# A change to a kernel

A Trainium2 kernel in raw Bass for eight cores. Each change is traced through the code before it is run; then its result is given, and at the end why.

## The inputs

From the reference program:

~~~python
D_MODEL = 1024
BATCH = 2
SEQ = 8192
DEPTH = 4
N_MIXERS = 3
CONF_CONV_WIDTH = 31
POOL_WINDOWS = (2, 4, 8, 16)
POOL_GROUPS = len(POOL_WINDOWS)
POOL_GROUP_DIM = D_MODEL // POOL_GROUPS
SHORT_CONV_WIDTH = 3
FFN_CONV_WIDTH = 3
D_FF = 2816
RMS_EPS = 1e-6
LN_EPS = 1e-5
N_A = (DEPTH + N_MIXERS - 1) // N_MIXERS
N_B = (DEPTH + N_MIXERS - 2) // N_MIXERS
N_C = (DEPTH + N_MIXERS - 3) // N_MIXERS
def setup_inputs(seed: int = 0) -> dict:
    key = jax.random.key(seed)
    ks = iter(jax.random.split(key, 40))
    d, f = D_MODEL, D_FF
    def nrm(shape, scale):
        return scale * jax.random.normal(next(ks), shape, jnp.float32)
    def gain(shape):
        return 1.0 + nrm(shape, 0.05)
    return {
        "x": nrm((BATCH, SEQ, d), 1.0),
        "c": nrm((BATCH, d), 1.0),
        "mod_w": nrm((DEPTH, d, 6 * d), 0.5 * d ** -0.5),
        "mod_b": nrm((DEPTH, 6 * d), 0.02),
        "norm_pre_mix": gain((DEPTH, d)),
        "norm_post_mix": gain((DEPTH, d)),
        "norm_pre_ffn": gain((DEPTH, d)),
        "norm_post_ffn": gain((DEPTH, d)),
        "a_pw1_w": nrm((N_A, d, 2 * d), d ** -0.5),
        "a_pw1_b": nrm((N_A, 2 * d), 0.02),
        "a_dw_w": nrm((N_A, CONF_CONV_WIDTH, d), CONF_CONV_WIDTH ** -0.5),
        "a_dw_b": nrm((N_A, d), 0.02),
        "a_ln_g": gain((N_A, d)),
        "a_ln_b": nrm((N_A, d), 0.02),
        "a_pw2_w": nrm((N_A, d, d), d ** -0.5),
        "a_pw2_b": nrm((N_A, d), 0.02),
        "b_group_w": nrm((N_B, POOL_GROUPS, POOL_GROUP_DIM, POOL_GROUP_DIM), POOL_GROUP_DIM ** -0.5),
        "b_group_b": nrm((N_B, d), 0.02),
        "b_scale": gain((N_B, d)),
        "c_in_w": nrm((N_C, d, 3 * d), d ** -0.5),
        "c_conv_w": nrm((N_C, SHORT_CONV_WIDTH, d), SHORT_CONV_WIDTH ** -0.5),
        "c_out_w": nrm((N_C, d, d), d ** -0.5),
        "f_up_w": nrm((DEPTH, d, 2 * f), d ** -0.5),
        "f_dw_w": nrm((DEPTH, FFN_CONV_WIDTH, 2 * f), FFN_CONV_WIDTH ** -0.5),
        "f_dw_b": nrm((DEPTH, 2 * f), 0.02),
        "f_down_w": nrm((DEPTH, f, d), f ** -0.5),
    }
~~~

## The kernel

This version passes the check below. Parts that the changes do not touch are left out, as marked.

~~~python
import numpy as np
import concourse.bass as bass
import concourse.mybir as mybir
from concourse.bass_utils import run_bass_kernel_spmd
F32 = mybir.dt.float32
BF16 = mybir.dt.bfloat16
AF = mybir.ActivationFunctionType
ALU = mybir.AluOpType
D = 1024
KC = 8
FF = 2816
NPAIR = 22
DEPTH = 4
# ... lines 14 to 16 left out
H = 86
TOK = 2048
T = TOK + H
CB = (0, 710, 1422, 2134)
NB = 3
STAGE = "AFBFCFAF"
OLO = (30, 32, 48, 50, 52, 54, 84, 86)
ILO = (0,) + OLO[:-1]
# ... lines 25 to 36 stand in the diff
def out_rng(S, b):
    return (OLO[S] if b == 0 else CB[b], CB[b + 1])
def in_rng(S, b):
    return (ILO[S] if b == 0 else CB[b], CB[b + 1])
def out_w(S, b):
    lo, hi = out_rng(S, b)
    return hi - lo
def in_w(S, b):
    lo, hi = in_rng(S, b)
    return hi - lo
# ... lines 47 to 54 left out
        for nm in ("npm", "nqm", "npf", "nqf"):
# ... lines 56 to 69 left out
VOFF, NV = _vec_layout()
# ... lines 71 to 75 left out
def bumps(st):
# ... lines 77 to 121 left out
    if k == "mfin":
        return {"ml": 2}
    return {}
def needs(st):
# ... lines 126 to 139 stand in the diff
    if k in ("dn", "pw2", "co", "grp"):
        return [((st, 0), "P", 1), (("y", S, b, j), "M", 2), (("sq", "y", S, b, j), "M", 1)]
# ... lines 142 to 148 stand in the diff
            r.append((("Sb", S, b), "M", 1))
        return r
    if k == "lst":
        return [((st, 0), "P", 1), (("q", S, b), "P", 1), (("nmr", S, b), "M", 2)]
    if k == "lna":
        return [((st, "n"), "N", 1), (("v", S, b, j), "M", 1)]
    if k == "bgl":
        return [("bgw", "M", 3)]
    if k == "bp":
        r = [((st, "n"), "N", 1), (("hB", b, j), "M", 2), (("TA", b, j), "M", 2)]
        if j >= 2:
            r.append((("TB", b, j), "M", 2))
        return r
    if k == "bf":
        return [(("pd", b, j), "M", 1)]
    if k == "cin":
# ... lines 165 to 175 stand in the diff
        return [((st, "n"),) + v("xu"), (("y", S, b, j),) + v("nm")]
    if k == "pre":
        return [((st, "n"),) + v("h")]
# ... lines 179 to 221 left out
def chain():
    L = []
    def add(st, cost, gap=0, after=()):
        L.append((st, cost, gap, tuple(after)))
    def root(fl, S, b, after=()):
# ... lines 227 to 229 left out
    def last_y(S, b):
        return ({"A": "pw2", "B": "grp", "C": "co", "F": "dn"}[STAGE[S]], S, b, KC - 1)
    def post(S, b):
# ... lines 233 to 239 stand in the diff
        after = [("mfin", layer(S), 0 if S % 2 == 0 else 2)]
        q = HUSE.index((S, b))
        if q >= 2:
            after.append(LASTH[HUSE[q - 2]])
# ... lines 244 to 250 stand in the diff
        add(("rc", "l", S, b, 0), 2.4, 1)
        add(("rc", "l", S, b, 1), 2.4)
        add(("lnr", S, b), 0.9)
        for kc in range(KC):
# ... lines 255 to 269 left out
        for kc in range(KC):
# ... lines 271 to 273 left out
    for S in range(8):
# ... lines 275 to 287 left out
HUSE = [(S, b) for S in range(8) if STAGE[S] != "B" for b in range(NB)]
LASTH = {(S, b): {"A": ("pw1", S, b, KC - 1), "C": ("cin", S, b, KC - 1), "F": ("up", S, b, NPAIR - 1)}[STAGE[S]]
         for S, b in HUSE}
def products():
    L = []
    for S in range(8):
        if STAGE[S] == "F":
            L += [("up", S, b, j) for b in range(NB) for j in range(NPAIR)]
        elif STAGE[S] == "C":
# ... lines 297 to 307 stand in the diff
    for S in range(8):
        for b in range(NB):
            if STAGE[S] == "F":
                L.append((("up", S, b, NPAIR - 1), 2, [("dn", S, b, m) for m in range(KC)]))
            elif STAGE[S] == "C":
                L.append((("cin", S, b, KC - 1), 2, [("co", S, b, m) for m in range(KC)]))
# ... lines 314 to 323 stand in the diff
        self.steps = []
        self.before = {}
# ... lines 326 to 332 stand in the diff
    def find(self, kind, n):
        f = self.free[kind]
        best = None
        for a in range(0, len(f) - n + 1, 2 if n == 2 else 1):
            if any(f[a + q] is None for q in range(n)):
# ... lines 338 to 344 stand in the diff
    def opens(self, st):
        done = []
        for name, kind, n in needs(st):
            a = self.find(kind, n)
            if a is None:
                for k2, a2, n2, old in done:
                    self.free[k2][a2:a2 + n2] = old
                return False
# ... lines 353 to 359 stand in the diff
    def emit(self, st):
        if not self.opens(st):
            return False
        self.before[st] = dict(self.total)
# ... lines 364 to 374 stand in the diff
    fg = products()
    wait_late = late()
    ready = []
    mods = []
# ... lines 379 to 388 stand in the diff
            if a[0] == "mfin":
# ... lines 390 to 395 stand in the diff
        return force or (state["budget"] > 0 and p.now - state["last"] >= gap)
    def bg_step():
        st, cost, gap, after = bg[0]
        if not p.emit(st):
            return False
        bg.pop(0)
        state["budget"] -= cost
        state["last"] = p.now
        return True
# ... lines 405 to 431 stand in the diff
                wait_late.remove(e)
    def force(st):
        while st not in p.when:
            if bg and bg_ok(True) and bg_step():
                continue
            if ready:
                product(ready.pop(0))
                continue
            for e in list(wait_late):
                if e[0] in p.when:
                    ready.extend(e[2])
                    wait_late.remove(e)
# ... lines 444 to 450 stand in the diff
            continue
        st = fg.pop(0)
        if st[0] in ("up", "pw1", "cin") and st[3] == 0:
# ... lines 454 to 461 stand in the diff
            product(ready.pop(0))
        force(e[0])
# ... lines 464 to 466 left out
    while bg or ready:
        if ready:
# ... lines 469 to 489 stand in the diff
        k = st[0]
        if k in ("ini", "post") and "sq" in bumps(st):
            ends.setdefault(("sum", "x", st[1], st[2]), []).append(val(st, "sq"))
        elif k in ("dn", "pw2", "grp", "co"):
            ends.setdefault(("sum", "y", st[1], st[2]), []).append(val(st, "sq"))
    return ends
SQ_END = square_ends()
def weight_uses():
# ... lines 498 to 506 stand in the diff
        elif k == "dn":
            for a in range(2):
# ... lines 509 to 518 left out
        elif k in ("pw2", "co"):
            nm, sem, ix = ("aw2", "p2", (s,)) if k == "pw2" else ("cwout", "co", ())
            if st[3] % 2 == 0:
                uses.append([st, None, [(nm, ix + (st[3] + q,), 0, 1024, q * 1024) for q in range(2)]])
            else:
# ... lines 524 to 531 stand in the diff
    return uses, of
WUSE, WOF = weight_uses()
WDMAS = []
# ... lines 535 to 544 left out
        self.sems = sems
        self.seen = {}
    def wait_ge(self, name, v):
        if v > self.seen.get(name, 0):
            self.seen[name] = v
            self.e.wait_ge(self.sems[name], v)
def build_program():
    nc = bass.Bass("TRN2", target_bir_lowering=False, dynamic_dma_scratch_size=4096)
    dram = {}
    def din(name, shape):
        dram[name] = nc.dram_tensor(name, list(shape), F32, kind="ExternalInput").ap()
        return dram[name]
    xin = din("xin", [128, KC, T])
# ... lines 558 to 560 left out
    din("awc", [2, KC, 128, 1024])
    din("aw2", [2, KC, 128, 1024])
# ... lines 563 to 569 stand in the diff
    invc_d = din("invc", [128, 64])
    out_d = nc.dram_tensor("out", [128, KC, TOK], F32, kind="ExternalOutput").ap()
    glud = nc.dram_tensor("glud", [2, KC, 128, DCOLS], BF16).ap()
    ctx = []
    def sb(name, shape, dt):
        g = nc.sbuf_tensor(name, list(shape), dt)
        t = g.__enter__()
# ... lines 577 to 583 stand in the diff
    nb_ = [sb(f"nb{i}", [128, 712], F32) for i in range(2)]
    sd = sb("sd", [128, 712], F32)
    vecs = sb("vecs_sb", [128, NV], F32)
# ... lines 587 to 593 left out
    maskt = sb("maskt", [128, H], F32)
    invct = sb("invct", [128, 64], F32)
    hist = sb("hist", [128, KC, 16], F32)
    ps = []
    for i in range(4):
        g = nc.psum_tensor(f"ps{i}", [128, 2, 512], F32)
        ps.append(g.__enter__())
# ... lines 601 to 607 stand in the diff
        ctx.append(g)
    def V(name, i):
        o = VOFF[name] + i
        return vecs[:, o:o + 1]
# ... lines 612 to 620 stand in the diff
    def two(ap):
        return ap.rearrange("p (b n) -> p b n", b=2)
    def cols(S, b):
        lo, hi = out_rng(S, b)
        return slice(lo, hi)
    def icols(S, b):
        lo, hi = in_rng(S, b)
# ... lines 628 to 631 left out
    def scale_of(S, kc):
        o = 0 if S % 2 == 0 else 16
        return lvec[:, layer(S), o + kc:o + kc + 1]
# ... lines 635 to 642 stand in the diff
    block = blk.__enter__()
    @block.sync
# ... lines 645 to 661 stand in the diff
                z = 1 if b == 0 else 0
                e.wait_ge("gl", val(st, "gl"))
                e.wait_ge("gk", val(st, "gk"))
                if u >= GRING:
# ... lines 666 to 686 stand in the diff
                e.wait_ge("xu", val(st, "xu"))
                sync.dma_start(out=out_d[:, kc, lo - H:hi - H], in_=xres[:, kc, lo:hi]).then_inc(sems["od"], 16)
        e.wait_ge("od", 16 * NB * KC)
    @block.gpsimd
    def _(pool):
        e = Eng(pool, sems)
        def free(name):
            for nm, v in place[name][1]:
                e.wait_ge(nm, v)
        for st in STEPS:
            for k in W_AT.get(st, ()):
                if k >= WRING:
                    e.wait_ge(*WUSE[k - WRING][1])
                for name, ix, o, n, at in WUSE[k][2]:
# ... lines 701 to 711 stand in the diff
                w = out_w(S, b)
                e.wait_ge("sil", val(st, "sil"))
                e.wait_ge("c2", val(st, "c2"))
                free(("g", S, b, j))
                pool.tensor_tensor(out=b16u(("g", S, b, j))[:, 0:w], in0=tb[place[st, "g"][0]][:, 0:w],
                                   in1=tb[place[st, "v"][0]][:, 0:w], op=ALU.mult).then_inc(sems["gm"], 1)
            elif k == "post":
# ... lines 719 to 722 left out
                pool.tensor_tensor(out=xs, in0=xs, in1=nb_[place[st, "n"][0]][:, 0:w], op=ALU.add).then_inc(
                    sems["xu"], 1)
            elif k == "conv" and st[3] > 0:
# ... lines 726 to 728 left out
                e.wait_ge("u2", val(st, "u2"))
# ... lines 730 to 738 left out
                pool.tensor_tensor(out=acc, in0=first, in1=f32u(("u2", S, b, m))[:, 0:w], op=ALU.add).then_inc(
                    sems["ls"], 1)
# ... lines 741 to 770 left out
    def _(pe):
        e = Eng(pe, sems)
        def free(name):
            for nm, v in place[name][1]:
                e.wait_ge(nm, v)
        def weight(st, a=0):
# ... lines 777 to 784 left out
        for st in STEPS:
            k = st[0]
            if k == "sum":
                _, fl, S, b = st
                n = (out_w(S, b) if S >= 0 else in_w(0, b)) // 2
                last = SQ_END[st]
                free((st, 0))
                for kc in range(KC):
                    e.wait_ge("sq", last[kc])
                    sq = b16u(("sq", fl, S, b, kc))
                    for q in range(2):
                        ins = pe.matmul(P((st, 0))[:, q, 0:n], lhsT=onesm[:, :], rhs=sq[:, q * n:(q + 1) * n],
                                        start=kc == 0, stop=kc == KC - 1)
                ins.then_inc(sems["st"], 1)
            elif k == "up":
                _, S, b, j = st
                n = out_w(S, b) // 2
                ho = hoff(S, b)
                have_h(S, b)
                wt = weight(st)
                for half in range(2):
                    free((st, half))
                    for kc in range(KC):
# ... lines 808 to 814 stand in the diff
                _, S, b, m = st
                n = out_w(S, b) // 2
                free((st, 0))
                for j in range(NPAIR):
                    wt = weight(st, j // 11)
                    e.wait_ge("gm", val(("up", S, b, j), "gm"))
                    g = b16u(("g", S, b, j))
                    for q in range(2):
                        ins = pe.matmul(P((st, 0))[:, q, 0:n], lhsT=wt[:, (j % 11) * 128:(j % 11 + 1) * 128],
                                        rhs=g[:, q * n:(q + 1) * n], start=j == 0, stop=j == NPAIR - 1)
                ins.then_inc(sems["dn"], 1)
            elif k == "pw1":
# ... lines 827 to 829 left out
                wt = weight(st)
                for half in (1, 0):
                    free((st, half))
                    for kc in range(KC):
# ... lines 834 to 840 stand in the diff
                _, S, b, m = st
# ... lines 842 to 848 stand in the diff
                    for q in range(2):
                        for s in range(4):
                            o = (kk * 4 + s) * 32
                            ins = pe.matmul(P((st, 0))[32 * s:32 * s + 32, q, 0:n], lhsT=wt[:, o:o + 32],
                                            rhs=G[:, s, 4 * kk + q * n:4 * kk + q * n + n],
                                            start=kk == 0, stop=kk == 7, tile_position=(0, 32 * s))
                ins.then_inc(sems["cv"], 1)
            elif k == "lst":
# ... lines 857 to 859 left out
                e.wait_ge("ls", val(("conv", S, b, KC - 1), "ls"))
                for q in range(2):
                    ins = pe.matmul(P((st, 0))[:, q, 0:n], lhsT=onesm[:, :],
                                    rhs=b16u(("Sb", S, b))[:, q * n:(q + 1) * n], start=True, stop=True)
                ins.then_inc(sems["st"], 1)
                free(("q", S, b))
                for m in range(KC):
                    e.wait_ge("lq", val(("conv", S, b, m), "lq"))
                    for q in range(2):
                        ins = pe.matmul(P(("q", S, b))[:, q, 0:n], lhsT=onesm[:, :],
                                        rhs=b16u(("lq", S, b, m))[:, q * n:(q + 1) * n], start=m == 0,
                                        stop=m == KC - 1)
                ins.then_inc(sems["st"], 1)
            elif k in ("pw2", "co"):
                _, S, b, m = st
                n = out_w(S, b) // 2
                wt = weight(st)
                wo = (m % 2) * 1024
                free((st, 0))
                for kc in range(KC):
                    if k == "pw2":
                        e.wait_ge("lh", val(("lna", S, b, kc), "lh"))
                        src = b16u(("v", S, b, kc))
                    else:
                        e.wait_ge("cr", val(("cin", S, b, kc), "cr"))
                        src = b16u(("r", S, b, kc))
                    for q in range(2):
                        ins = pe.matmul(P((st, 0))[:, q, 0:n], lhsT=wt[:, wo + kc * 128:wo + (kc + 1) * 128],
                                        rhs=src[:, q * n:(q + 1) * n], start=kc == 0, stop=kc == KC - 1)
                ins.then_inc(sems["p2" if k == "pw2" else "co"], 1)
            elif k == "grp":
# ... lines 891 to 893 left out
                e.wait_ge("dbg", 16)
                free((st, 0))
                for kk in range(2):
                    e.wait_ge("pd", val(("bf", 2, b, 2 * g + kk), "pd"))
                    o = g * 512 + kk * 256 + (m % 2) * 128
                    for q in range(2):
                        ins = pe.matmul(P((st, 0))[:, q, 0:n], lhsT=b16u("bgw", 3)[:, o:o + 128],
                                        rhs=b16u(("pd", b, 2 * g + kk))[:, q * n:(q + 1) * n], start=kk == 0,
                                        stop=kk == 1)
                ins.then_inc(sems["gr"], 1)
            elif k == "cin":
                _, S, b, m = st
                n = out_w(S, b) // 2
                ho = hoff(S, b)
# ... lines 908 to 910 left out
                for u in range(3):
                    free((st, u))
                    for kc in range(KC):
                        wt = weight(st, kc // 4)
# ... lines 915 to 921 stand in the diff
    def _(act):
        e = Eng(act, sems)
        def free(name):
            for nm, v in place[name][1]:
                e.wait_ge(nm, v)
        e.wait_ge("dcv", 16)
        act.activation(out=cb[:], in_=cb[:], func=AF.Silu, bias=0.0, scale=1.0).then_inc(sems["cs"], 1)
        e.wait_ge("dvec", 16)
        e.wait_ge("kn", 1)
        for st in STEPS:
# ... lines 932 to 946 left out
            elif k == "post" and st[1] < 7:
# ... lines 948 to 951 left out
                act.activation(out=b16u(sq)[:, 0:out_w(S, b)], in_=xres[:, kc, cols(S, b)],
                               func=AF.Square).then_inc(sems["sq"], 1)
# ... lines 954 to 971 stand in the diff
                i = layer(S)
                n = out_w(S, b) // 2
                fdw, fdb = VOFF[f"fdw{i}"], VOFF[f"fdb{i}"]
                for half, nm in ((0, "g"), (1, "v")):
                    ch = half * NPAIR + j
                    t = tb[place[st, nm][0]]
                    e.wait_ge("up", val(st, "up", half + 1))
                    free((st, nm))
                    act.activation(out=two(t[:, 0:2 * n]), in_=P((st, half))[:, :, 2:n + 2], func=AF.Identity,
                                   scale=vecs[:, fdw + 88 + ch: fdw + 89 + ch],
                                   bias=vecs[:, fdb + ch: fdb + ch + 1]).then_inc(sems["tap"], 1)
# ... lines 983 to 986 left out
            elif k in ("dn", "co"):
# ... lines 988 to 992 left out
                act.copy(out=two(f32u(y)[:, 0:2 * n]), in_=P((st, 0))[:, :, 0:n]).then_inc(sems["ya"], 1)
                free(sq)
                act.activation(out=two(b16u(sq)[:, 0:2 * n]), in_=P((st, 0))[:, :, 0:n], func=AF.Square).then_inc(
# ... lines 996 to 1026 left out
                               func=AF.Identity, bias=bi, scale=1.0).then_inc(sems["u2"], 1)
                free(("lq", S, b, m))
                act.activation(out=two(b16u(("lq", S, b, m))[:, 0:2 * n]), in_=P((st, 0))[:, :, 0:n],
                               func=AF.Square, bias=bi, scale=1.0).then_inc(sems["lq"], 1)
# ... lines 1031 to 1069 left out
            elif k == "cin":
# ... lines 1071 to 1073 left out
                e.wait_ge("ci", val(st, "ci", 1))
                free((st, "v"))
                act.copy(out=two(tv[:, 0:2 * n + 4]), in_=P((st, 0))[:, :, 0:n + 2]).then_inc(sems["cvv"], 1)
# ... lines 1077 to 1081 left out
    def _(dve):
        e = Eng(dve, sems)
        def free(name):
            for nm, v in place[name][1]:
                e.wait_ge(nm, v)
# ... lines 1087 to 1089 left out
        e.wait_ge("dvec", 16)
        o1, o2 = VOFF["bgb"], VOFF["bsc"]
        dve.tensor_tensor(out=bgb2[:, :], in0=vecs[:, o1:o1 + KC], in1=vecs[:, o2:o2 + KC], op=ALU.mult).then_inc(
            sems["kn"], 1)
        for st in STEPS:
# ... lines 1095 to 1104 stand in the diff
                _, i, part = st
                a, b = PARTS[part]
                mb = VOFF[f"modb{i}"]
                e.wait_ge("mt", BEFORE[st]["mt"])
                dve.tensor_tensor(out=modT[:, i, a:b], in0=modT[:, i, a:b], in1=vecs[:, mb + a:mb + b],
                                  op=ALU.add).then_inc(sems["ml"], 1)
                e.wait_ge("ml", val(st, "ml", 1))
                if part % 2 == 0:
                    w = VOFF[f"np{'m' if part == 0 else 'f'}{i}"]
                    dve.scalar_tensor_tensor(out=lvec[:, i, 8 * part:8 * part + 8], in0=modT[:, i, a + 8:b],
                                             scalar=1.0, in1=vecs[:, w:w + 8], op0=ALU.add,
                                             op1=ALU.mult).then_inc(sems["ml"], 1)
                else:
                    w = VOFF[f"nq{'m' if part == 1 else 'f'}{i}"]
                    dve.tensor_tensor(out=lvec[:, i, 8 * part:8 * part + 8], in0=modT[:, i, a:b],
                                      in1=vecs[:, w:w + 8], op=ALU.mult).then_inc(sems["ml"], 1)
            elif k == "rc":
# ... lines 1122 to 1126 left out
                dve.reciprocal(out=sd[:, c0:c1], in_=sd[:, c0:c1]).then_inc(sems["rc"], 1)
            elif k == "post":
                _, S, b, kc = st
                w = out_w(S, b)
                e.wait_ge("ml", val(("mfin", layer(S), 1 if S % 2 == 0 else 3), "ml"))
                e.wait_ge("rc", val(("rc", "y", S, b, 1), "rc"))
                last = {"A": "pw2", "B": "grp", "C": "co", "F": "dn"}[STAGE[S]]
                e.wait_ge("ya", val((last, S, b, kc), "ya"))
                free((st, "n"))
                dve.scalar_tensor_tensor(out=nb_[place[st, "n"][0]][:, 0:w], in0=f32u(("y", S, b, kc))[:, 0:w],
                                         scalar=gate_of(S, kc), in1=sd[:, 0:w], op0=ALU.mult,
                                         op1=ALU.mult).then_inc(sems["nm"], 1)
            elif k in ("pre", "bp"):
                _, S, b, kc = st
                w = in_w(S, b)
                e.wait_ge("rc", val(("rc", "x", S - 1, b, 1), "rc"))
                free((st, "n"))
                dve.tensor_tensor(out=nb_[place[st, "n"][0]][:, 0:w], in0=xres[:, kc, icols(S, b)], in1=sd[:, 0:w],
                                  op=ALU.mult).then_inc(sems["nm"], 1)
                if k == "bp" and b == 0:
                    hd = f32u(("hB", b, kc))[:, 16:16 + H - ILO[2]]
                    e.wait_ge("dmask", 16)
                    e.wait_ge("h", val(st, "h"))
                    dve.tensor_tensor(out=hd, in0=hd, in1=maskt[:, ILO[2]:H], op=ALU.mult).then_inc(sems["mk"], 1)
# ... lines 1151 to 1161 stand in the diff
                n = out_w(S, b) // 2
                for half, nm in ((0, "g"), (1, "v")):
# ... lines 1164 to 1167 left out
                    dve.scalar_tensor_tensor(out=t, in0=pp[:, :, 1:n + 1],
                                             scalar=vecs[:, fdw + 44 + ch: fdw + 45 + ch], in1=t, op0=ALU.mult,
                                             op1=ALU.add).then_inc(sems["c1"], 1)
                    e.wait_ge("c1", val(st, "c1", half + 1))
                    dve.scalar_tensor_tensor(out=t, in0=pp[:, :, 0:n], scalar=vecs[:, fdw + ch: fdw + ch + 1], in1=t,
                                             op0=ALU.mult, op1=ALU.add).then_inc(sems["c2"], 1)
            elif k == "pw1":
                _, S, b, m = st
                n = in_w(S, b) // 2
                gl = b16u(("gl", S, b, m))
                e.wait_ge("pw", val(st, "pw", 2))
# ... lines 1179 to 1182 left out
                dve.scalar_tensor_tensor(out=two(gl[:, 2:2 + 2 * n]), in0=P((st, 0))[:, :, 0:n],
                                         scalar=V(f"ab1{S // 6}", m), in1=two(tb[place[st, "s"][0]][:, 0:2 * n]),
                                         op0=ALU.add, op1=ALU.mult).then_inc(sems["gl"], 1)
                if b == 0:
                    lo = ILO[S]
# ... lines 1188 to 1191 left out
            elif k == "lvr":
                _, S, b = st
                n = out_w(S, b) // 2
                lst = ("lst", S, b)
# ... lines 1196 to 1215 left out
                dve.tensor_tensor(out=nt, in0=f32u(("u2", S, b, kc))[:, 0:w], in1=sd[:, 0:w], op=ALU.mult).then_inc(
                    sems["nm"], 1)
# ... lines 1218 to 1274 left out
    up = np.asarray(inp["f_up_w"], f).reshape(DEPTH, KC, 128, 2, NPAIR, 128)
    sh["wup"] = np.ascontiguousarray(up.transpose(0, 4, 2, 1, 3, 5)).reshape(DEPTH, NPAIR, 128, 2048)
    dn = np.asarray(inp["f_down_w"], f).reshape(DEPTH, NPAIR, 128, KC, 128)
# ... lines 1278 to 1289 left out
    ci = np.asarray(inp["c_in_w"], f)[0].reshape(KC, 128, 3, KC, 128)
    sh["cwin"] = np.ascontiguousarray(ci.transpose(3, 1, 0, 2, 4)).reshape(KC, 128, 3072)
    co = np.asarray(inp["c_out_w"], f)[0].reshape(KC, 128, KC, 128)
# ... lines 1293 to 1329 left out
    mask = np.ones((128, H), f)
# ... lines 1331 to 1339 left out
    xin = np.ascontiguousarray(rows.T.reshape(KC, 128, T).transpose(1, 0, 2))
# ... lines 1341 to 1361 left out
~~~

## The check

Each version is built for the chip and then run in the instruction-level simulator with its race detector on. The run must end, and the outputs must be finite and agree with the reference within bounds. A version can fail by a data race, a semaphore race, a deadlock, NaN or inf, wrong values, a read of memory that it has not written, or a refusal by the build. The simulator fills memory that was never written with NaN and refuses most reads of bytes that still belong to an earlier tile. The race detector takes semaphore waits and drains, with what follows from them, as order. Queue order serves between TensorE's matmuls and transposes, except in the row-tile case below; on another engine it does not order a compute instruction's write after an earlier compute instruction's read, whatever the distance. It also counts as data races, when nothing orders them, two engines on one PSUM bank and 32-partition quadrant, reads included; two matmuls from different row tiles of one tiling mode into one bank and quadrant; and two Pool instructions in which different Q7 cores both read or both write the same 16 partitions, the cores being counted from each operand's start partition. A wait on an engine's compute instruction covers its earlier compute instructions. Most reads of SBUF or PSUM bytes last written under another tensor's name are refused, padding included.

## Change 1, to the kernel above

~~~diff
--- before.py
+++ after.py
@@ -25,12 +25,12 @@
 RMS_EPS = 1e-6
 LN_EPS = 1e-5
 UW = 370
-UNITS = 57
+UNITS = 72
 WRING = 4
 WDEPTH = 3
 TW = 716
-HW = 4 + 712
 GRING = 4
+MRING = 8
 DCOLS = T + 2
 def layer(S):
     return S // 2
@@ -126,14 +126,16 @@
     k, S, b, j = (tuple(st) + (None, None, None))[:4]
     if k == "ini":
         return [(("sq", "x", -1, b, j), "M", 1)]
-    if k in ("sum", "post", "pre", "lst", "lvr", "lna", "bp", "bf"):
-        pass
+    if k == "mld":
+        return [(("mod", S, b), "M", 3)]
+    if k == "gld":
+        return [(("G", S, b, j), "M", 4)]
     if k == "sum":
         return [((st, 0), "P", 1)]
     if k == "post":
         return [((st, "n"), "N", 1)] + ([(("sq", "x", S, b, j), "M", 1)] if S < 7 else [])
     if k == "pre":
-        return [((st, "n"), "N", 1)]
+        return [((st, "n"), "N", 1), (("h", S, b, j), "M", 1)]
     if k == "up":
         return [((st, 0), "P", 1), ((st, 1), "P", 1), ((st, "g"), "T", 1), ((st, "v"), "T", 1),
                 (("g", S, b, j), "M", 1)]
@@ -142,7 +144,7 @@
     if k == "pw1":
         return [((st, 0), "P", 1), ((st, 1), "P", 1), ((st, "s"), "T", 1), (("gl", S, b, j), "M", 1)]
     if k == "conv":
-        r = [((st, 0), "P", 1), (("G", S, b, j), "M", 4), (("u2", S, b, j), "M", 2), (("lq", S, b, j), "M", 1)]
+        r = [((st, 0), "P", 1), (("u2", S, b, j), "M", 2), (("lq", S, b, j), "M", 1)]
         if j == 1:
             r.append((("S", S, b), "M", 2))
         if j == KC - 1:
@@ -165,11 +167,12 @@
         return [((st, 0), "P", 1), ((st, 1), "P", 1), ((st, 2), "P", 1), ((st, "v"), "T", 1), ((st, "z"), "T", 1),
                 ((st, "t"), "T", 1), (("r", S, b, j), "M", 1)]
     return []
-NGL = [0]
 def closes(st, at):
     k, S, b, j = (tuple(st) + (None, None, None))[:4]
     def v(sem, q=None):
         return sem, at[sem] + (bumps(st)[sem] if q is None else q)
+    if k == "mod":
+        return [(("mod", S, b),) + v("mt")]
     if k == "sum":
         return [((st, 0),) + v("sd")] + [(("sq", S, b, j, kc),) + v("st") for kc in range(KC)]
     if k == "post":
@@ -233,7 +236,7 @@
         root("y", S, b, [last_y(S, b)])
         for kc in range(KC):
             after = [("mfin", layer(S), 1 if S % 2 == 0 else 3)] if kc == 0 else []
-            add(("post", S, b, kc), 1.0, 0, after)
+            add(("post", S, b, kc), 1.5, 0, after)
         if S < 7:
             root("x", S, b)
     def pre(S, b):
@@ -244,7 +247,7 @@
         for kc in range(KC):
             add(("pre", S, b, kc), 0.95, 0, after)
         if b == 0:
-            add(("mask", S, b), 0.8, 1)
+            add(("mask", S, b), 1.8, 1)
     def norm_a(S, b):
         add(("lst", S, b), 0.3, 1, [("conv", S, b, KC - 1)])
         add(("lvr", S, b), 1.8, 1)
@@ -297,11 +300,15 @@
             L += [("cin", S, b, m) for b in range(NB) for m in range(KC)]
         elif STAGE[S] == "A":
             L += [("pw1", S, 0, m) for m in range(KC)]
+            L += [("gld", S, 0, 0), ("gld", S, 0, 1)]
             for m in range(KC):
-                L += [("pw1", S, 1, m), ("conv", S, 0, m)]
-            L += [("pw1", S, 2, m) for m in range(KC)]
-            L += [("conv", S, 1, m) for m in range(KC)]
-            L += [("conv", S, 2, m) for m in range(KC)]
+                L += [("pw1", S, 1, m)] + ([("gld", S, 0, m + 2)] if m < KC - 2 else []) + [("conv", S, 0, m)]
+            L += [("pw1", S, 2, m) for m in range(KC - 2)] + [("gld", S, 1, 0), ("pw1", S, 2, KC - 2)]
+            L += [("gld", S, 1, 1), ("pw1", S, 2, KC - 1)]
+            rest = [(b, m) for b in (1, 2) for m in range(KC)]
+            for q, (b, m) in enumerate(rest):
+                L += [("gld", S) + rest[q + 2]] if q + 2 < len(rest) else []
+                L.append(("conv", S, b, m))
     return L
 def late():
     L = []
@@ -314,10 +321,11 @@
             elif STAGE[S] == "A":
                 L.append((("lna", S, b, KC - 1), 1, [("pw2", S, b, m) for m in range(KC)]))
     return L
-CREDIT = {"up": 1.2, "dn": 5.0, "pw1": 3.6, "conv": 2.5, "pw2": 2.2, "cin": 3.0, "co": 2.2}
-MODS_PER = {"up": 1, "dn": 2, "pw1": 1, "conv": 1, "pw2": 1, "cin": 1, "co": 1}
+CREDIT = {"up": 1.15, "dn": 5.5, "pw1": 3.6, "conv": 3.0, "pw2": 2.2, "cin": 3.0, "co": 2.2}
+MODS_PER = {"up": 0.25, "dn": 1.0, "pw1": 0.6, "conv": 0.6, "pw2": 0.5, "cin": 0.9, "co": 0.5}
 CAP = 6.0
 POOLED = {(1, 1): 0, (1, 2): 1, (3, 0): 2}
+SPARE = 5
 PARTS = ((0, 16), (16, 24), (24, 40), (40, 48))
 class Plan:
     def __init__(self):
@@ -326,7 +334,8 @@
         self.total = dict.fromkeys(SEMS, 0)
         self.when = {}
         self.now = 0
-        self.free = {"P": [(0, None)] * 4, "T": [(0, None)] * 4, "N": [(0, None)] * 2, "M": [(0, None)] * UNITS}
+        self.free = {"P": [(0, ())] * 4, "T": [(0, ())] * 4, "N": [(0, ())] * 2, "M": [(0, ())] * UNITS}
+        self.hend = {}
         self.place = {}
         self.held = {}
         self.peak = 0
@@ -338,7 +347,7 @@
                 continue
             last = max(f[a + q][0] for q in range(n))
             lone = n == 1 and kind == "M" and a ^ 1 < len(f) and f[a ^ 1] is not None
-            key = (lone, last)
+            key = (last,) if kind != "M" else (lone, a) if n == 1 else (-a,)
             if best is None or key < best[0]:
                 best = (key, a)
         return None if best is None else best[1]
@@ -353,7 +362,7 @@
             old = self.free[kind][a:a + n]
             done.append((kind, a, n, old))
             self.free[kind][a:a + n] = [None] * n
-            self.place[name] = (a, tuple(dict.fromkeys(o[1] for o in old if o[1] is not None)))
+            self.place[name] = (a, tuple(dict.fromkeys(x for o in old for x in o[1])))
             self.held[name] = (kind, a, n)
         self.peak = max(self.peak, sum(x is None for x in self.free["M"]))
         return True
@@ -364,11 +373,29 @@
         self.steps.append(st)
         self.when[st] = self.now
         for name, sem, value in closes(st, self.total):
-            kind, a, n = self.held.pop(name)
-            self.free[kind][a:a + n] = [(len(self.steps), (sem, value))] * n
+            self.give(name, ((sem, value),))
+        k = st[0]
+        if k in ("up", "pw1", "cin") and LASTH[st[1], st[2]] == st:
+            sem = {"up": "up", "pw1": "pw", "cin": "ci"}[k]
+            hb = st[1], st[2]
+            self.hend[hb] = (sem, self.total[sem] + bumps(st)[sem])
+            for kc in range(KC):
+                nxt = ("pre", st[1], st[2] + 1, kc)
+                if k == "pw1" or st[2] == NB - 1:
+                    self.give(("h",) + hb + (kc,), (self.hend[hb],))
+                elif nxt in self.when:
+                    self.give(("h",) + hb + (kc,), (self.hend[hb], ("h", self.before[nxt]["h"] + 1)))
+        if k == "pre" and st[2] > 0 and STAGE[st[1]] != "A" and (st[1], st[2] - 1) in self.hend:
+            hb = st[1], st[2] - 1
+            self.give(("h",) + hb + (st[3],), (self.hend[hb], ("h", self.total["h"] + 1)))
         for s, n in bumps(st).items():
             self.total[s] += n
         return True
+    def give(self, name, pairs):
+        kind, a, n = self.held.pop(name)
+        self.free[kind][a:a + n] = [(len(self.steps), pairs)] * n
+    def room(self):
+        return sum(x is not None for x in self.free["M"])
 def make_plan():
     p = Plan()
     bg = chain()
@@ -379,10 +406,26 @@
     for i in range(DEPTH):
         for part, (a, b) in enumerate(PARTS):
             mods += [("mod", i, t) for t in range(a, b)] + [("mfin", i, part)]
-    state = {"budget": 0.0, "last": -9}
+    loads = [("mld",) + m[1:] for m in mods if m[0] == "mod"]
+    state = {"budget": 0.0, "last": -9, "mods": 0.0}
+    def flying():
+        return sum(1 for m in p.held if m[0] == "mod")
+    def load(most, spare):
+        while loads and flying() < most and p.room() >= 3 + spare:
+            if not p.emit(loads[0]):
+                return
+            loads.pop(0)
+    def mod_next():
+        m = mods.pop(0)
+        if m[0] == "mod":
+            if ("mld",) + m[1:] not in p.when:
+                assert loads[0] == ("mld",) + m[1:] and p.emit(loads.pop(0)), m
+            state["budget"] -= 1.25
+        p.emit(m)
     def mod_to(st):
         while st not in p.when:
-            assert p.emit(mods.pop(0))
+            load(4, SPARE)
+            mod_next()
     def bg_ok(force):
         st, cost, gap, after = bg[0]
         for a in after:
@@ -390,6 +433,8 @@
                 if force or state["budget"] > 3:
                     mod_to(a)
             if a not in p.when:
+                if a in LASTH.values() and force:
+                    continue
                 return False
             if not force and a[0] != "mfin" and p.now - p.when[a] < 1:
                 return False
@@ -405,27 +450,37 @@
     def product(st):
         if st[0] == "dn" and st[3] == 0:
             q = POOLED.get((st[1], st[2]))
-            while q is not None and ("post", 2, q, KC - 1) not in p.when:
-                assert bg_ok(True) and bg_step(), ("stuck", st, bg[0])
-        want = 3 + sum(n for _, kind, n in needs(st) if kind == "M")
-        while sum(x is not None for x in p.free["M"]) < want and bg and bg_ok(True) and bg_step():
-            pass
-        while not p.emit(st):
+            while q is not None and ("sum", "y", 2, q) not in p.when:
+                if not (bg_ok(True) and bg_step()):
+                    assert flying(), ("stuck", st, bg[0])
+                    mod_next()
+        want = SPARE + sum(n for _, kind, n in needs(st) if kind == "M")
+        while p.room() < want or not p.emit(st):
             if bg and bg_ok(True) and bg_step():
                 continue
+            if mods and flying():
+                mod_next()
+                continue
+            if p.emit(st):
+                break
             raise AssertionError(("no room", st, bg[0], sorted(map(str, p.held))))
+        if st[0] == "gld":
+            return
         p.now += 1
-        state["budget"] = min(CAP, state["budget"] + CREDIT[st[0]])
-        nm = 0
+        more = 1.1 if st[0] == "up" and (st[1], st[2]) in POOLED else 0.0
+        state["budget"] = min(CAP, state["budget"] + CREDIT[st[0]] + more)
+        state["mods"] = min(2.0, state["mods"] + MODS_PER[st[0]])
         while bg and bg_ok(False):
             if not bg_step():
                 break
-        while mods and nm < MODS_PER[st[0]] and (state["budget"] > 1.0 or st[0] in ("pw1", "conv", "pw2")):
-            m = mods.pop(0)
-            p.emit(m)
-            if m[0] == "mod":
-                state["budget"] -= 1.25
-                nm += 1
+        while mods and state["mods"] >= 1.0 and state["budget"] > -4:
+            if mods[0][0] == "mod":
+                at = p.when.get(("mld",) + mods[0][1:])
+                if at is None or p.now - at < 2:
+                    break
+                state["mods"] -= 1.0
+            mod_next()
+        load(3, 12)
         for e in list(wait_late):
             if e[0] in p.when and p.now - p.when[e[0]] > e[1]:
                 ready.extend(e[2])
@@ -444,7 +499,14 @@
                     break
             else:
                 raise AssertionError(("stuck", st, bg[0]))
-    mod_to(("mfin", 0, 0))
+    p.emit(("ldx", 0))
+    load(MRING, 0)
+    while ("mfin", 0, 0) not in p.when:
+        mod_next()
+        load(MRING, 0)
+        if flying() < MRING - 2 and ("ldx", 1) not in p.when:
+            p.emit(("ldx", 1))
+    p.emit(("ldx", 2))
     while fg or ready:
         if ready:
             product(ready.pop(0))
@@ -454,8 +516,6 @@
             force(("mask", st[1], 0) if st[2] == 0 else ("pre", st[1], st[2], KC - 1))
             if STAGE[st[1]] == "F" and st[2] == 0 and STAGE[st[1] - 1] == "A":
                 force(("pw2", st[1] - 1, 1, KC - 1))
-        if st[0] == "up" and st[2:] == (0, 20) and STAGE[st[1] - 1] == "A":
-            force(("pw2", st[1] - 1, 2, KC - 1))
         product(st)
     for e in list(wait_late):
         while ready:
@@ -469,21 +529,16 @@
             product(ready.pop(0))
         else:
             assert bg_ok(True) and bg_step(), bg[0]
-    while mods:
-        p.emit(mods.pop(0))
+    assert not mods
     return p
 PLAN = make_plan()
 STEPS = PLAN.steps
 BEFORE = PLAN.before
-HIX = {hb: q for q, hb in enumerate(HUSE)}
+MLDS = [s[1:] for s in STEPS if s[0] == "mld"]
 GLUS = [s for s in STEPS if s[0] == "pw1"]
 CONVS = [s for s in STEPS if s[0] == "conv"]
 def val(st, sem, q=None):
     return BEFORE[st][sem] + (bumps(st).get(sem, 0) if q is None else q)
-def LASTH_SEM(hb):
-    st = LASTH[hb]
-    sem = {"up": "up", "pw1": "pw", "cin": "ci"}[st[0]]
-    return sem, val(st, sem)
 def square_ends():
     ends = {}
     for st in STEPS:
@@ -498,9 +553,9 @@
     uses, of = [], {}
     for st in STEPS:
         k = st[0]
-        if k in ("sum", "rc"):
+        if k not in ("up", "dn", "pw1", "conv", "cin", "pw2", "co"):
             continue
-        i = st[1] if k == "mod" else layer(st[1])
+        i = layer(st[1])
         s = i // 3
         if k == "up":
             uses.append([st, ("up", val(st, "up")), [("wup", (i, st[3]), 0, 2048, 0)]])
@@ -524,8 +579,6 @@
                 uses[of[(k, st[1], st[2], st[3] - 1), 0]][1] = (sem, val(st, sem))
                 of[st, 0] = of[(k, st[1], st[2], st[3] - 1), 0]
                 continue
-        elif k == "mod":
-            uses.append([st, ("mt", val(st, "mt")), [("modw", (i, st[2]), 0, 1024, 0)]])
         else:
             continue
         of.setdefault((st, 0), len(uses) - 1)
@@ -563,7 +616,7 @@
     din("cwin", [KC, 128, 3072])
     din("cwout", [KC, 128, 1024])
     bgw = din("bgw", [128, 2048])
-    din("modw", [DEPTH, 48, 128, 1024])
+    modw = din("modw", [DEPTH, 48, 128, 1024])
     vecs_d = din("vecs", [128, NV])
     cvec_d = din("cvec", [128, D])
     mask_d = din("mask", [128, H])
@@ -577,7 +630,6 @@
         ctx.append(g)
         return t
     xres = sb("xres", [128, KC, T], F32)
-    hb = [sb(f"hb{i}", [128, KC, HW], BF16) for i in range(2)]
     arena = sb("arena", [128, UNITS * UW], F32)
     wsl = [sb(f"wslot{i}", [128, 2048], BF16) for i in range(WRING)]
     tb = [sb(f"tb{i}", [128, TW], F32) for i in range(4)]
@@ -601,7 +653,8 @@
         ctx.append(g)
     sems = {}
     names = list(SEMS) + [f"w{i}" for i in range(WRING)] + [f"gw{i}" for i in range(GRING)]
-    names += ["gr0", "gr1", "x0", "x1", "x2", "dvec", "dcv", "dmask", "dinv", "dbg", "od"]
+    names += [f"gl{i}" for i in range(GRING)] + [f"md{i}" for i in range(MRING)]
+    names += ["x0", "x1", "x2", "dvec", "dcv", "dmask", "dinv", "dbg", "od"]
     for nm in names:
         g = nc.semaphore("s_" + nm)
         sems[nm] = g.__enter__()
@@ -612,9 +665,9 @@
     place = PLAN.place
     def P(name):
         return ps[place[name][0]]
-    def f32u(name):
+    def f32u(name, n=2):
         a = place[name][0]
-        return arena[:, a * UW:(a + 2) * UW]
+        return arena[:, a * UW:(a + n) * UW]
     def b16u(name, n=1):
         a = place[name][0]
         return arena[:, a * UW:(a + n) * UW].bitcast(BF16)
@@ -635,8 +688,8 @@
     def shift_of(S, kc):
         o = 0 if S % 2 == 0 else 24
         return modT[:, layer(S), o + kc:o + kc + 1]
-    def hbuf(S, b):
-        return hb[HIX[S, b] % 2]
+    def hbuf(S, b, kc):
+        return b16u(("h", S, b, kc))
     def hoff(S, b):
         return 4 + out_rng(S, b)[0] - 2 - in_rng(S, b)[0]
     blk = nc.Block()
@@ -645,17 +698,27 @@
     def _(sync):
         e = Eng(sync, sems)
         sync.dma_start(out=cb[:], in_=cvec_d).then_inc(sems["dcv"], 16)
-        for b in range(NB):
-            for q in range(2):
-                sync.dma_start(out=xres[:, 4 * q:4 * q + 4, CB[b]:CB[b + 1]],
-                               in_=xin[:, 4 * q:4 * q + 4, CB[b]:CB[b + 1]]).then_inc(sems[f"x{b}"], 16)
-            if b == 0:
-                sync.dma_start(out=vecs[:], in_=vecs_d).then_inc(sems["dvec"], 16)
-                sync.dma_start(out=maskt[:], in_=mask_d).then_inc(sems["dmask"], 16)
-                sync.dma_start(out=invct[:], in_=invc_d).then_inc(sems["dinv"], 16)
         for st in STEPS:
             k = st[0]
-            if k == "pw1":
+            if k == "ldx":
+                b = st[1]
+                for q in range(2):
+                    sync.dma_start(out=xres[:, 4 * q:4 * q + 4, CB[b]:CB[b + 1]],
+                                   in_=xin[:, 4 * q:4 * q + 4, CB[b]:CB[b + 1]]).then_inc(sems[f"x{b}"], 16)
+                if b == 0:
+                    sync.dma_start(out=vecs[:], in_=vecs_d).then_inc(sems["dvec"], 16)
+                    sync.dma_start(out=maskt[:], in_=mask_d).then_inc(sems["dmask"], 16)
+                    sync.dma_start(out=invct[:], in_=invc_d).then_inc(sems["dinv"], 16)
+            elif k == "mld":
+                _, i, t = st
+                q = MLDS.index((i, t))
+                if q >= MRING:
+                    e.wait_ge("mt", q - MRING + 1)
+                for nm, v in place["mod", i, t][1]:
+                    e.wait_ge(nm, v)
+                sync.dma_start(out=f32u(("mod", i, t), 3)[:, 0:D], in_=modw[i, t]).then_inc(
+                    sems[f"md{q % MRING}"], 16)
+            elif k == "pw1":
                 _, S, b, m = st
                 u = GLUS.index(st)
                 lo, hi = in_rng(S, b)
@@ -666,21 +729,22 @@
                     e.wait_ge(f"gw{u % GRING}", 16 * (u // GRING))
                 sync.dma_start(out=glud[S // 6, m][:, 1 + lo - z:1 + hi],
                                in_=b16u(("gl", S, b, m))[:, 2 - z:2 + hi - lo]).then_inc(sems[f"gw{u % GRING}"], 16)
-            elif k == "conv":
-                _, S, b, m = st
-                c = CONVS.index(st)
+            elif k == "gld":
+                _, S, b, m = st
+                c = CONVS.index(("conv", S, b, m))
                 u = GLUS.index(("pw1", S, b, m))
                 lo = out_rng(S, b)[0]
                 wid = out_w(S, b) + 28
                 e.wait_ge(f"gw{u % GRING}", 16 * (u // GRING + 1))
-                if c >= 2:
-                    e.wait_ge(f"gr{c % 2}", 64 * (c // 2))
+                if c >= GRING:
+                    e.wait_ge(f"gl{c % GRING}", 64 * (c // GRING))
                 for nm, v in place["G", S, b, m][1]:
                     e.wait_ge(nm, v)
                 G = b16u(("G", S, b, m), 4).rearrange("p (q i) -> p q i", q=4)
                 for s in range(4):
                     src = glud[S // 6, m][:, lo - 30 + s:lo - 30 + s + wid].rearrange("(q c) i -> c q i", q=4)
-                    sync.dma_start(out=G[32 * s:32 * s + 32, :, 0:wid], in_=src).then_inc(sems[f"gr{c % 2}"], 16)
+                    sync.dma_start(out=G[32 * s:32 * s + 32, :, 0:wid], in_=src).then_inc(
+                        sems[f"gl{c % GRING}"], 16)
             elif k == "post" and st[1] == 7:
                 _, S, b, kc = st
                 lo, hi = out_rng(S, b)
@@ -701,11 +765,8 @@
                     src = dram[name]
                     for q in ix:
                         src = src[q]
-                    if name == "modw":
-                        dst = wsl[k % WRING][:, :].bitcast(F32)
-                    else:
-                        dst = wsl[k % WRING][:, at:at + n]
-                    pool.dma_start(out=dst, in_=src[:, o:o + n]).then_inc(sems[f"w{k % WRING}"], 16)
+                    pool.dma_start(out=wsl[k % WRING][:, at:at + n], in_=src[:, o:o + n]).then_inc(
+                        sems[f"w{k % WRING}"], 16)
             k = st[0]
             if k == "up":
                 _, S, b, j = st
@@ -808,7 +869,7 @@
                         for q in range(2):
                             ins = pe.matmul(P((st, half))[:, q, 0:n + 2],
                                             lhsT=wt[:, kc * 256 + half * 128: kc * 256 + half * 128 + 128],
-                                            rhs=hbuf(S, b)[:, kc, ho + q * n:ho + q * n + n + 2],
+                                            rhs=hbuf(S, b, kc)[:, ho + q * n:ho + q * n + n + 2],
                                             start=kc == 0, stop=kc == KC - 1)
                     ins.then_inc(sems["up"], 1)
             elif k == "dn":
@@ -834,7 +895,7 @@
                         for q in range(2):
                             ins = pe.matmul(P((st, half))[:, q, 0:n],
                                             lhsT=wt[:, kc * 256 + half * 128: kc * 256 + half * 128 + 128],
-                                            rhs=hbuf(S, b)[:, kc, 4 + q * n:4 + q * n + n],
+                                            rhs=hbuf(S, b, kc)[:, 4 + q * n:4 + q * n + n],
                                             start=kc == 0, stop=kc == KC - 1)
                     ins.then_inc(sems["pw"], 1)
             elif k == "conv":
@@ -842,7 +903,7 @@
                 n = out_w(S, b) // 2
                 c = CONVS.index(st)
                 wt = weight(st)
-                e.wait_ge(f"gr{c % 2}", 64 * (c // 2 + 1))
+                e.wait_ge(f"gl{c % GRING}", 64 * (c // GRING + 1))
                 free((st, 0))
                 G = b16u(("G", S, b, m), 4).rearrange("p (q i) -> p q i", q=4)
                 for kk in range(8):
@@ -915,7 +976,7 @@
                         o = (kc % 4) * 384 + (2 - u) * 128
                         for q in range(2):
                             ins = pe.matmul(P((st, u))[:, q, 0:n + 2], lhsT=wt[:, o:o + 128],
-                                            rhs=hbuf(S, b)[:, kc, ho + q * n:ho + q * n + n + 2],
+                                            rhs=hbuf(S, b, kc)[:, ho + q * n:ho + q * n + n + 2],
                                             start=kc == 0, stop=kc == KC - 1)
                     ins.then_inc(sems["ci"], 1)
     @block.scalar
@@ -954,18 +1015,15 @@
             elif k == "pre":
                 _, S, b, kc = st
                 w = in_w(S, b)
-                hd = hbuf(S, b)
-                if kc == 0:
-                    q = HIX[S, b]
-                    if q >= 2:
-                        e.wait_ge(*LASTH_SEM(HUSE[q - 2]))
-                    e.wait_ge("ml", val(("mfin", layer(S), 0 if S % 2 == 0 else 2), "ml"))
-                    if b > 0 and STAGE[S] != "A":
-                        wp = 4 + in_w(S, b - 1)
-                        e.wait_ge("h", val(("pre", S, b - 1, KC - 1), "h"))
-                        act.copy(out=hd[:, :, 2:4], in_=hbuf(S, b - 1)[:, :, wp - 2:wp])
+                hd = hbuf(S, b, kc)
+                e.wait_ge("ml", val(("mfin", layer(S), 0 if S % 2 == 0 else 2), "ml"))
+                free(("h", S, b, kc))
+                if b > 0 and STAGE[S] != "A":
+                    wp = 4 + in_w(S, b - 1)
+                    e.wait_ge("h", val(("pre", S, b - 1, kc), "h"))
+                    act.copy(out=hd[:, 2:4], in_=hbuf(S, b - 1, kc)[:, wp - 2:wp])
                 e.wait_ge("nm", val(st, "nm"))
-                act.activation(out=hd[:, kc, 4:4 + w], in_=nb_[place[st, "n"][0]][:, 0:w], func=AF.Identity,
+                act.activation(out=hd[:, 4:4 + w], in_=nb_[place[st, "n"][0]][:, 0:w], func=AF.Identity,
                                scale=scale_of(S, kc), bias=shift_of(S, kc)).then_inc(sems["h"], 1)
             elif k == "up":
                 _, S, b, j = st
@@ -1095,10 +1153,10 @@
             k = st[0]
             if k == "mod":
                 _, i, t = st
-                q = WOF[st, 0]
-                wt = wsl[q % WRING][:, :].bitcast(F32)
+                q = MLDS.index((i, t))
+                wt = f32u(("mod", i, t), 3)[:, 0:D]
                 e.wait_ge("cs", 1)
-                e.wait_ge(f"w{q % WRING}", WDMAS[q])
+                e.wait_ge(f"md{q % MRING}", 16 * (q // MRING + 1))
                 dve.scalar_tensor_tensor(out=wt, in0=wt, scalar=1.0, in1=cb[:, :], op0=ALU.mult, op1=ALU.mult,
                                          accum_out=modT[:, i, t:t + 1]).then_inc(sems["mt"], 1)
             elif k == "mfin":
@@ -1151,11 +1209,12 @@
             elif k == "mask":
                 _, S, b = st
                 lo = ILO[S]
-                hd = hbuf(S, b)[:, :, 4:4 + H - lo]
                 e.wait_ge("dmask", 16)
                 e.wait_ge("h", val(("pre", S, b, KC - 1), "h"))
-                dve.tensor_tensor(out=hd, in0=hd, in1=maskt[:, None, lo:H].to_broadcast([128, KC, H - lo]),
-                                  op=ALU.mult).then_inc(sems["mk"], 1)
+                for kc in range(KC):
+                    hd = hbuf(S, b, kc)[:, 4:4 + H - lo]
+                    ins = dve.tensor_tensor(out=hd, in0=hd, in1=maskt[:, lo:H], op=ALU.mult)
+                ins.then_inc(sems["mk"], 1)
             elif k == "up":
                 _, S, b, j = st
                 fdw = VOFF[f"fdw{layer(S)}"]
~~~

### Trace

1. Hunks in order.
- Constants: `UNITS` goes from 57 to 72, `HW` goes, `MRING = 8` arrives.
- `needs`/`closes`: `mld` opens 3 arena units, `gld` opens the 4 units of G, `pre` opens one h unit, and `mod` frees its units on `mt`.
- Costs, the `chain` gaps and the `products` order: `gld` is placed two ahead of `conv`.
- `late`, `CREDIT`, `MODS_PER`, `SPARE`: planner tuning.
- `Plan`: free entries hold tuples of waits; `emit` frees h units; `give` and `room` are new.
- `make_plan`: `loads`, `flying`, `load`, `mod_next`; `ldx` steps 0, 1, 2; the start-up loop; the tail `assert not mods`.
- `weight_uses`: `mod` leaves the weight ring.
- Buffers: `hb` goes; h lives in `arena`. Semaphores `gl0..3` and `md0..7` replace `gr0/gr1`.
- Sync: x loads move into `ldx`; `mld`, `gld` are added.
- Pool, PE, ACT, DVE: operands follow; `mask` becomes eight instructions.

2. SBUF space. Removed: 2 × 8 × 716 × 2 = 22,912 bytes per partition. Added: 15 × 370 × 4 = 22,200. The total falls by 712 bytes, so no space fault comes from here.

3. Does an h row fit one unit? A unit is 370 fp32, or 740 bf16. For b=1, `4 + w` is 4 + 712 = 716. `up` reads from `ho = 2` to 2 + 712 + 2 = 716. For S=1, b=0: ho = 4, n = (710 − 32)/2 = 339, end 4 + 680 = 684, and the write ends at 4 + 710 − 30 = 684. Every column read is written: columns 2:4 by `act.copy(out=hd[:, 2:4], ...)`, the rest by the activation.

4. Can an h unit be reused while the halo copy of the next block still reads it? With b < 2 and a stage other than A, `give` receives `self.hend[hb]` and `("h", ... + 1)`, the latter being the increment of the next block's `pre` for that kc. That activation follows the copy on ACT, and a wait on an engine's compute instruction covers its earlier compute instructions. When `pre` comes after the last product, the second branch gives the unit with `self.total["h"] + 1`, before the totals advance, so the value is right. For A or b = 2 the product's own count suffices.

5. `mask` writes eight disjoint units and only the last increments `mk`; the wait on it covers the other seven. The copy for b=1 reads `wp - 2:wp`, while mask writes from column 4 for H − lo columns, so they are disjoint.

6. The `gl` ring. For c = 0..3 there is no ring wait; c = 4 waits `gl0` ≥ 64, and the PE waits 64*(c//4 + 1). Four DMAs of 16 give 64. The order of `gld` equals that of `conv`: (0,0), (0,1), then m+2, then (1,0), (1,1), and so on through `rest[q + 2]`. Increments of c + 4 begin only after c is full, so no wait passes on a mixed count. The reads of `glud` for block 1 reach 31 columns into block 0, whose `gw` waits the same queue made earlier. The Trainium skill's DMA page requires just that: the later DMA's issuer waits on the earlier one's full semaphore.

7. The `md` ring. `mld` q ≥ 8 waits `mt` ≥ q − 7. `flying() < most` with most ≤ 8 means that at least q − 7 mods precede it in `STEPS`, so the wait points backwards. DVE waits `16 * (q // MRING + 1)`, with one DMA of 16 per use. This closes too. The operand is 1024 of 1110 fp32 in three units.

8. Are all three x loads emitted? Formerly `for b in range(NB)` issued them unconditionally. Now `p.emit(("ldx", 0))` and `p.emit(("ldx", 2))` are unconditional, but block 1 depends on `if flying() < MRING - 2 and ("ldx", 1) not in p.when:`, that is, fewer than 6 in flight.
Start: `load(MRING, 0)` emits `mld` until `flying()` is 8, holding 24 of 72 units, room 48.
First trip: `mod_next()` emits mod (0,0); `closes` returns `("mod", 0, 0)`, so `give` pops it and flying is 7. Then `load(MRING, 0)` finds flying 7 < 8 and room 51 ≥ 3, emits the ninth load, and flying is 8. The test 8 < 6 is false.

9. Could `load` fail to refill? `find` for n = 3 steps by 1 and takes the highest run of free units; only mod units are held at this point, and the three just freed are themselves a run. `loads` has 4 × 48 = 192 entries. Middle trip, mod (0,8): 7, then 8, false. Sixteenth trip, mod (0,15): 24 loads emitted in all, flying 8, false. Seventeenth trip pops `("mfin", 0, 0)`; flying stays 8, false, and the loop ends. So `("ldx", 1)` is never emitted there.

10. Is there another emitter? No other printed line names it; `chain`, `products` and `force` as printed emit no `ldx`. Nothing asserts its presence, since neither `needs` nor `after` refers to it, so the planner does not object. On sync, the DMA into `xres[:, :, 710:1422]` and the 32 counts on `x1` are issued only under `k == "ldx"` with b = 1. `x1` therefore stays at 0 for the whole run.

11. What consumes it? The `ini` branch on ACT is left out (inside lines 932 to 946). `x0`, `x1`, `x2` exist as semaphores, and their only printed increments are these loads; an `ini` of block 1 that reads `xres` in the passing version needs order against the loads, and that is what `x1` provides. That wait now has no producer. ACT stops there, `sq` stalls, then the PE's sum, then everything behind.

12. Remaining risk: `p.emit` assertions over 72 units depend on a full plan run, which the page cannot settle; no printed line shows one failing. Without the x1 wait, the read would be of unwritten bytes instead.

13. Weighing: the missing load is certain on every schedule and is met early, at the first use of block 1. The rings and h lifetimes close. The forecast is a hang on `x1`, ahead of an unwritten read or a planner assertion.

Verdict before the run: it deadlocks (chance of passing: 4 in 100).

### Result

The version deadlocked.

~~~text
DeadlockException: Deadlock detected!
simulate(): machine quiescent with 5 timeline(s) still parked — deadlock:
  Core 0: ACT is stuck at I-26418 (EventSemaphore, just before kernel.py:998): s_x1 (Sem166) is 0 and must be >= 32. Nothing found on this core adds to it.
  Core 0: PE is stuck at I-3928 (EventSemaphore, just before kernel.py:857): s_sq (Sem100) is 8 and must be >= 9. ACT I-26420 (Activation, kernel.py:998) would add 1, but comes 2 instructions after I-26418, where ACT is stuck; 375 more instructions would add to it.
  Core 0: PL is stuck at I-959 (EventSemaphore, just before kernel.py:768): s_pw (Sem117) is 16 and must be >= 18. PE I-3970 (Matmult, kernel.py:896) would add 1, but comes 42 instructions after I-3928, where PE is stuck; 79 more instructions would add to it.
  Core 0: DVE is stuck at I-30735 (EventSemaphore, just before kernel.py:1185): s_sd (Sem102) is 1 and must be >= 2. ACT I-26429 (Activation, kernel.py:1006) would add 1, but comes 11 instructions after I-26418, where ACT is stuck; 52 more instructions would add to it.
  Core 0: SP is stuck at I-130 (EventSemaphore, just before kernel.py:730): s_gl (Sem119) is 8 and must be >= 9. DVE I-30756 (TensorScalarPtr, kernel.py:1242) would add 1, but comes 21 instructions after I-30735, where DVE is stuck; 39 more instructions would add to it.
~~~

## Trying a fix

Steps 8 to 11 found this: ACT needs `s_x1` at 32, it stands at 0, and nothing adds to it; PE, PL, DVE and SP stall behind. The repair must emit `("ldx", 1)` once; dropping the `flying()` term keeps it inside the start-up loop.

~~~diff
--- before.py
+++ after.py
@@ -505,5 +505,5 @@
         mod_next()
         load(MRING, 0)
-        if flying() < MRING - 2 and ("ldx", 1) not in p.when:
+        if ("ldx", 1) not in p.when:
             p.emit(("ldx", 1))
     p.emit(("ldx", 2))
~~~

The first trip now emits `("ldx", 1)` after the ninth `mld`, whose wait for `mt` at 1 needs only `dcv` and loads already issued. Two DMAs give `x1` its 32. `ldx` holds no arena unit, so the plan keeps its other steps and places. The remaining risk is a second fault that the early stop hid, in the moved h units, the `gl` ring or the `md` ring; those close when read, so a pass is likelier. Chance of passing: 80 in 100.

The patched version passed the check.

The run confirms that block 1's load was the missing producer and that nothing the early stop had hidden fails this check; the patched version was not run on a chip. The patch cures the fault. It gives up the threshold's delay: block 1's two DMAs now stand on the sync queue ahead of the tenth modulation load. The call could also stand after the loop, beside `p.emit(("ldx", 2))`.

## Why change 1 failed

The deciding rule, from the code and the message, is that a wait whose only producer is conditional is met only if the condition occurs. The kernel before the change issued every x load in `for b in range(NB)`, ahead of the walk over `STEPS`, so no planner decision could drop one. A chip would hang too, because the program contains no increment; the Trainium skill's page on debugging hangs lists unsatisfiable semaphore waits as a cause. No chip was run.

The trace in hindsight. The forecast before the first run was right, and by the real cause. Steps 8 to 10 decided it, and they hold. The recount agrees: 8 + 16 = 24 loads by mod (0,15), of 192 in all.

Step 1 is loose: it lists the `chain` gaps and `late` among the changes, but the printed hunks alter only two costs in `chain` (1.0 to 1.5 and 0.8 to 1.8) and show `late` as unchanged context.

Step 11 inferred the `x1` wait from left-out ACT lines, and the message confirms it. Step 12 left open whether the planner's assertions hold over 72 units; the first run settles that, since the program was built and reached the simulator. Its alternative, a read of unwritten bytes, is also settled: ACT parked at the wait. The trace named no second fault, and the patched version showed none in the check.

To carry over. When an unconditional load becomes a planner step behind a threshold, run the loop to see whether the tested quantity can cross it after every refill. Then match each wait that the removed load served to a step that is certainly emitted.
